# A change to a kernel

A Trainium2 kernel in Tile. Each change is traced through the code before it is run; then its result is given, and at the end why.

## The inputs

From the reference program:

~~~python
D_MODEL = 1024
BATCH = 1
SEQ = 256
DEPTH = 2
GRID_W = 64
CTX_LEN = 256
MIX_WIDTH = D_MODEL
M_HEADS = 4
M_DV = MIX_WIDTH // (2 * M_HEADS)
M_DK = M_DV // 2
M_CHUNK = 128
A_HEADS = 8
A_KV_HEADS = 2
A_GROUP = A_HEADS // A_KV_HEADS
A_DH = (MIX_WIDTH - M_HEADS * M_DV) // A_HEADS
Q_BLOCK = 128
ROPE_THETA = 10000.0
D_FF = ((8 * D_MODEL // 3 + 127) // 128) * 128
N_EXPERTS = 8
TOP_K = 2
D_FF_EXPERT = 7 * D_MODEL // 2
EPS = 1e-6
SPLIT_SIZES = (M_HEADS * M_DK, M_HEADS * M_DK, M_HEADS * M_DV, M_HEADS * M_DV, 4 * M_HEADS,
               A_HEADS * A_DH, A_KV_HEADS * A_DH, A_KV_HEADS * A_DH)
D_IN = sum(SPLIT_SIZES)
kernel_name = 'hybrid_mlstm_gqa_moe_dit_prefix'
_drawn_inputs = setup_inputs
def setup_inputs(seed: int = 0) -> dict:
    key = jax.random.key(seed)
    ks = jax.random.split(key, 26)
    D = D_MODEL
    n_dense = (DEPTH + 1) // 2
    n_moe = DEPTH // 2
    def nrm(k, shape, scale):
        return jax.random.normal(k, shape, jnp.float32) * scale
    f_bias = jnp.linspace(3.0, 6.0, M_HEADS, dtype=jnp.float32)
    mlstm_gate_b = jnp.concatenate([
        nrm(ks[8], (DEPTH, M_HEADS), 0.1),
        f_bias + nrm(ks[9], (DEPTH, M_HEADS), 0.1),
        nrm(ks[10], (DEPTH, M_HEADS), 0.1),
        f_bias + nrm(ks[11], (DEPTH, M_HEADS), 0.1)], axis=-1)
    return {
        'x': nrm(ks[0], (BATCH, SEQ, D), 1.0),
        'c': nrm(ks[1], (BATCH, D), 1.0),
        'ctx': nrm(ks[2], (BATCH, CTX_LEN, D), 1.0),
        'c_ctx': nrm(ks[3], (D,), 1.0),
        'ada_w': nrm(ks[4], (DEPTH, D, 6 * D), 0.5 * D ** -0.5),
        'ada_b': nrm(ks[5], (DEPTH, 6 * D), 0.02),
        'norm1_w': 1.0 + nrm(ks[6], (DEPTH, D), 0.02),
        'norm2_w': 1.0 + nrm(ks[7], (DEPTH, D), 0.02),
        'w_in': nrm(ks[12], (DEPTH, D, D_IN), D ** -0.5),
        'mlstm_gate_b': mlstm_gate_b,
        'mlstm_norm_w': 1.0 + nrm(ks[13], (DEPTH, M_HEADS * M_DV), 0.02),
        'q_norm_w': 1.0 + nrm(ks[14], (DEPTH, A_DH), 0.02),
        'k_norm_w': 1.0 + nrm(ks[15], (DEPTH, A_DH), 0.02),
        'w_out': nrm(ks[16], (DEPTH, MIX_WIDTH, D), MIX_WIDTH ** -0.5),
        'ffn_w_gate': nrm(ks[17], (n_dense, D, D_FF), D ** -0.5),
        'ffn_w_up': nrm(ks[18], (n_dense, D, D_FF), D ** -0.5),
        'ffn_w_down': nrm(ks[19], (n_dense, D_FF, D), D_FF ** -0.5),
        'moe_router': nrm(ks[20], (n_moe, D, N_EXPERTS), D ** -0.5),
        'moe_w_gate': nrm(ks[21], (n_moe, N_EXPERTS, D, D_FF_EXPERT), D ** -0.5),
        'moe_w_up': nrm(ks[22], (n_moe, N_EXPERTS, D, D_FF_EXPERT), D ** -0.5),
        'moe_w_down': nrm(ks[23], (n_moe, N_EXPERTS, D_FF_EXPERT, D), D_FF_EXPERT ** -0.5),
        'final_norm_w': 1.0 + nrm(ks[24], (D,), 0.02),
    }
def setup_inputs(seed=0):
    import zlib
    import numpy as np
    out = dict(_drawn_inputs(seed))
    spreads = {}
    factors = {'norm1_w': 3.885,
     'norm2_w': 4.067,
     'mlstm_norm_w': 6.29,
     'q_norm_w': 8.0,
     'k_norm_w': 8.0,
     'final_norm_w': 2.856}
    for name, (base, spread) in spreads.items():
        noise = np.random.default_rng([zlib.crc32(name.encode()), seed]).standard_normal(out[name].shape)
        drawn = base * np.exp(spread * noise) if base else spread * noise
        out[name] = jnp.asarray(drawn.astype(out[name].dtype))
    for name, factor in factors.items():
        out[name] = (out[name] * factor).astype(out[name].dtype)
    return out
~~~

## The kernel

This version passes the check below. Parts that the changes do not touch are left out, as marked.

~~~python
import math
from contextlib import ExitStack
import numpy as np
import concourse.bass as bass
from concourse import mybir
from concourse._compat import with_exitstack
F32 = mybir.dt.float32
F32R = mybir.dt.float32r
BF = mybir.dt.bfloat16
I32 = mybir.dt.int32
AF = mybir.ActivationFunctionType
ALU = mybir.AluOpType
AX = mybir.AxisListType
PSUM = bass.MemoryType.PSUM
D = 1024
KT = 8
TOK = 512
CTX = 256
EPS = 1e-6
NFF = 22
FCUT = 24
FE = 3584
NE = 8
BIG = 1e30
NRAW = 2
NWH = 5
UB = 4
# ... lines 28 to 35 stand in the diff
NRW = (8, 8)
UNITS = ["g", "k0", "k1", "q0", "q1", "v0", "v1", "v2", "v3",
         "ak", "a0", "o0", "a1", "a2", "a3", "av", "o1", "o2", "o3"]
NU = len(UNITS)
HEAD = 3
ORDER = [0, 1, 4, 5, 2, 6, 7, 3]
TAIL = 3
TAILD = 3
C_ID = 0
C_COS = 128
C_SIN = 384
# ... lines 47 to 57 left out
def tile_hybrid(ctx: ExitStack, tc, a, tap=None):
    nc = tc.nc
    tap = tap or (lambda *_: None)
# ... lines 61 to 63 left out
    psum = [PS.enter_context(tc.tile_pool(name="psum", bufs=1, space=PSUM)), dict(mm=4, ax=4)]
    def ps(tag="ax", dt=F32, name=None):
        return psum[0].tile([128, 512], dt, tag=tag, name=name or f"ps_{tag}", bufs=psum[1][tag])
    def weave(*streams):
        live = [[t, i, g, dt] for i, (g, t, dt) in enumerate(streams)]
# ... lines 69 to 76 left out
    def run(g):
        for _ in g:
            pass
    def step(g, n=1):
        for _ in range(n):
# ... lines 82 to 88 left out
    PA = pa.enter_context(tc.tile_pool(name="pa", bufs=1, side="right", reuse_waits="tile"))
# ... lines 90 to 103 left out
    class Stream:
        def __init__(self, src):
            self.src, self.raw, self.w, self.ahead = src, [], [], 0
        def load(self, p):
            while len(self.raw) <= min(p, self.src.shape[0] - 1):
                t = PW.tile([128, 1024], F32, tag="raw", name="raw", bufs=NRAW)
                nc.sync.dma_start(t, self.src[len(self.raw)])
                self.raw.append(t)
        def ensure(self, p):
            while len(self.w) <= min(p, self.src.shape[0] - 1):
                self.load(len(self.w) + self.ahead)
# ... lines 115 to 117 left out
                act.activation(h, raw, AF.Copy)
                dve.tensor_sub(l, raw, h)
                self.w.append((h, l))
        def tile(self, i):
            self.ensure(i // 8 + 1)
            s = slice(i % 8 * 128, (i % 8 + 1) * 128)
            return [w[:, s] for w in self.w[i // 8]]
    stream = Stream(a["ws"])
    ident = sml[:, 158:286]
# ... lines 127 to 135 left out
    def late_consts():
# ... lines 137 to 139 left out
        dve.tensor_copy(identb, ident)
# ... lines 141 to 152 left out
    def ada(layer, part, pool, tag, n, bufs):
# ... lines 154 to 157 left out
        def load(k):
# ... lines 159 to 164 left out
        def products(o, k, row, first, last):
            for kt in range(KT):
                g = kt % 4
                t, z = w[k][kt * n // KT], kt % (KT // n) * 256
                pe.matmul(o[32 * g:32 * g + 32, 0:256], cz[:, kt, 16 - 2 * row:48 - 2 * row], t[:, z:z + 256],
                          start=(first and kt < 4), stop=(last and kt >= 4), tile_position=(0, 32 * g))
        def sums(o, ks):
            row = P1.tile([128, 256], F32, tag="u", name="adarow", bufs=UB)
            act.activation(row, o[:, 0:256], AF.Copy)
            o = ps("ax", name="adas")
            for i in range(2):
                pe.transpose(o[:, i * 128:(i + 1) * 128], row[:, i * 128:(i + 1) * 128], ident)
# ... lines 177 to 187 left out
        for i, (_, products, sums, k) in enumerate(todo):
            if k == 0:
                o = ps("ax", name="ada")
# ... lines 191 to 199 left out
    def square_add(acc, k, lo, hi=TOK):
        if k == 0:
            act.activation(acc[:, lo:hi], x[k][:, lo:hi], AF.Square)
        else:
            sq = PA.tile([128, TOK], F32, tag="sc", name="sq", bufs=4)
# ... lines 205 to 208 left out
    def rsqrt(pool, v, out, tag):
        n = v.shape[1]
        t = pool.tile([128, n], I32, tag=tag + "t", name="rst", bufs=2)
        y = pool.tile([128, n], F32, tag=tag + "y", name="rsy", bufs=2)
        u = t.bitcast(F32)
        dve.tensor_scalar(t, v.bitcast(I32), 1, None, op0=ALU.logical_shift_right)
        dve.tensor_scalar(y.bitcast(I32), t, -1.0, float(0x5F3759DF), op0=ALU.mult, op1=ALU.add)
        for i in range(3):
            dve.tensor_mul(u, y, y)
            dve.scalar_tensor_tensor(u, u, -0.5, v, op0=ALU.mult, op1=ALU.mult)
            dve.scalar_tensor_tensor(out if i == 2 else y, u, 1.5, y, op0=ALU.add, op1=ALU.mult)
    HALVES = ((0, 256, 1), (256, 512, 0))
    class Stats:
        def __init__(self, acc):
            self.acc, self.b = acc, None
# ... lines 224 to 227 left out
                self.b = ps("ax", name="rbc")
            s = ps("ax", name="ss")
# ... lines 230 to 235 left out
        def spread(self, lo, hi):
            t0, t1 = lo // 128, hi // 128
            for t in range(t0, t1):
                pe.matmul(self.b[:, t * 128:(t + 1) * 128], self.r[:, t - t0:t - t0 + 1].to_broadcast([128, 128]),
                          ident, start=True, stop=True)
# ... lines 241 to 253 left out
    def modulated(A, b, layer, which, halves, ks=range(KT)):
# ... lines 255 to 284 left out
                o[u] = ps("mm", name="mm")
# ... lines 286 to 293 left out
            o[u] = ps("mm", name="mm")
# ... lines 295 to 301 left out
                o[u] = ps("mm", name="mm")
# ... lines 303 to 308 left out
    def mixer(layer, pool, extra):
# ... lines 310 to 316 left out
        first = gemm(units(UNITS[:HEAD]), hp, lambda *z: evacs[0](*z), KT, head=HEAD, halves=not full)
        for _ in range(KT - 1 if full else 2 * KT - 1):
# ... lines 319 to 321 left out
        def tile(name, shape, tag=None, bufs=1, dt=F32):
            return M.tile(shape, dt, name=name, tag=tag or name, bufs=bufs)
        gt = tile("gt", [128, TOK])
# ... lines 325 to 350 left out
        def evac(key, o, *_):
# ... lines 352 to 364 left out
                    pt = ps("ax", name="vT")
# ... lines 366 to 371 left out
            elif key[0] == "a":
# ... lines 373 to 375 left out
                sq = PA.tile([128, TOK], F32, tag="sc", name="sq", bufs=4)
                act.activation(sq[:, lo:], o[:, lo:], AF.Square)
                def sums():
                    if not ssq:
                        ssq.append(ps("ax", name="ssq"))
                    if i == 4:
                        pe.matmul(ssq[0][0:32, :], cs[:, C_SEL - 128 + 32:C_SEL - 128 + 64], sq, start=True, stop=False,
                                  tile_position=(0, 0))
# ... lines 384 to 429 left out
            pt = ps("ax", name="gT")
# ... lines 431 to 453 left out
        def mlstm_head(h):
# ... lines 455 to 457 left out
            for d in range(2):
                r = 32 * d + h
                U = ps("ax", name="U")
# ... lines 461 to 469 left out
                for masked in (False, True):
# ... lines 471 to 475 left out
                    for s in range(4):
                        ts = [t for t in sees(d, s) if (t == s) == masked]
                        for t0, t1 in runs_of(ts):
                            oo = off[d, s, t0]
                            act.activation(Et[:, oo:oo + (t1 - t0) * 128], U[:, t0 * 128:t1 * 128], AF.Exp,
                                           scale=-1.0, bias=gc[:, s, d, h:h + 1])
                    yield
            for ss in ((0,), (1,), (2, 3)):
                p = ps("mm", name="S")
# ... lines 485 to 500 left out
                    op = ps("ax", name="O")
# ... lines 502 to 529 left out
            pt = ps("ax", name="hT")
# ... lines 531 to 545 left out
            pt = ps("ax", name="qkT")
# ... lines 547 to 557 left out
            pt = ps("ax", name="qkr")
# ... lines 559 to 568 left out
                b = ps("ax", name="qb")
# ... lines 570 to 574 left out
                rp = ps("ax", name="rp")
# ... lines 576 to 587 left out
        def attend(j):
            op = None
            segs = ([(0, 2)] if full else []) + [(2, 4)]
            for t0, ns in segs:
                PT = {}
                n = ns * 128
                for hv in range(2):
# ... lines 595 to 603 left out
                                sp[0] = ps("mm", name="sc")
                            s_ = sp[0][:, t * 256:(t + 1) * 256]
                        else:
                            s_ = ps("mm", name="sc")
# ... lines 608 to 614 left out
                    for t in range(2):
# ... lines 616 to 618 left out
                        q = ps("ax", name="pT")
                        for s in range(ns):
                            pe.transpose(q[:, s * 128:(s + 1) * 128], p[:, s * 128:(s + 1) * 128], ident)
                        src = q[:, :n].rearrange("p (s t) -> p s t", s=ns)
                        dst = pt[:, :, t * 128:(t + 1) * 128]
# ... lines 624 to 628 left out
                    op = ps("ax", name="av")
# ... lines 630 to 638 left out
        done = []
# ... lines 640 to 654 left out
        def projections(keys):
            yield from gemm(units(keys), hp, evac, KT)
            flush()
            done.append(True)
        def at():
            while not set(qa_keys) <= ready:
                yield
            yield from qk_norm()
            for j in range(4):
                yield from attend(j)
# ... lines 665 to 668 left out
        run(gg)
        run(qv)
        flush()
        rest = projections(UNITS[9:])
        weave(*zip((rest, ml(), at(), extra), *STEPS[layer]))
    def add_gated(layer, i, m, o, lo, hi):
        for c0, c1, j in HALVES:
            if lo <= c0 < hi:
                dve.scalar_tensor_tensor(x[m][:, c0:c1], o[:, c0:c1], mod(layer, i, j)[:, m:m + 1], x[m][:, c0:c1],
                                         op0=ALU.mult, op1=ALU.add)
# ... lines 679 to 683 left out
    def bridge(p, tail, acc, layer, which, g):
# ... lines 685 to 687 left out
        nxt = base[0] // 8
        step(p, tail)
        stream.ensure(nxt)
        step(p)
        S.sums(0, CTX)
        stream.ensure(nxt + 1)
# ... lines 694 to 696 left out
        run(p)
        stream.ensure(nxt + 2)
# ... lines 699 to 707 left out
    def ffn(acc):
        with tc.tile_pool(name="ff", bufs=1, reuse_waits="tile") as FF:
            f_rhs = [[], []]
            hold = {}
            def evac(key, o, *_):
                kind, m = key
                if kind == "g":
                    s = PA.tile([128, TOK], F32, tag="sc", name="sg", bufs=4)
# ... lines 716 to 722 left out
                act.activation(H, f, AF.Copy)
                dve.tensor_sub(L, f, H)
                f_rhs[m // 11].append((H, L))
            def evac_d(key, o, lo, hi):
                half, m = key
                add_gated(0, 5, m, o, lo, hi)
                if half == 1:
# ... lines 730 to 733 left out
            down = lambda i: [(0, (i, m)) for m in range(KT)]
            yield from gemm(gu[:FCUT], hp, evac, KT, head=HEAD, halves=True)
            yield from gemm(down(0), f_rhs[0], evac_d, 11)
            yield from gemm(gu[FCUT:], hp, evac, KT)
            yield from gemm(down(1), f_rhs[1], evac_d, 11, head=HEAD, tail=TAILD)
    a0, mx = ExitStack(), ExitStack()
    A0 = a0.enter_context(tc.tile_pool(name="a0", bufs=1))
    def mixer_pool(name, before=None):
# ... lines 742 to 748 left out
    load, products, sums = ada(0, 0, lambda: A0, "a0", 1, 6)
    load(0)
    stream.load(1)
    load(1)
    load(2)
    stream.load(2)
    for k in range(3, 6):
        load(k)
# ... lines 757 to 763 left out
    def products0(k):
        o = ps("ax", name="ada")
# ... lines 766 to 770 left out
    for k in range(KT):
# ... lines 772 to 774 left out
        if k + 6 < KT:
            load(k + 6)
        sums(row, [k])
        for j in range(2):
            dve.scalar_tensor_tensor(A[:, k, j:j + 1], mod(0, 1, j)[:, k:k + 1], 1.0, n1[:, 0, k:k + 1],
                                     op0=ALU.add, op1=ALU.mult)
# ... lines 781 to 786 left out
    run(g)
    mx.close()
    acc = [new_acc()]
    p = project(0, 0, acc)
    acc2 = []
    g = ffn(acc2)
    bridge(p, TAIL, acc, 0, 1, g)
    p, g = g, mixer(1, mixer_pool("mix1"), adas(lambda: mx.pool, (1, 1), (1, 2)))
    bridge(p, TAILD, acc2, 1, 0, g)
    run(g)
# ... lines 797 to 807 stand in the diff
                i = len(self.t) % sum(NRW)
# ... lines 809 to 815 stand in the diff
            self.issue(self.n)
            return self.t[self.n - n:self.n]
        def done(self, left):
# ... lines 819 to 827 stand in the diff
    wr0 = P1.tile([128, KT, NE], F32, name="wr0")
    nc.gpsimd.dma_start(wr0, a["router"])
    step(p, HEAD)
    g2 = RW.tile([128, D], F32, name="g2")
    g2c = mod(1, 5, 0)
    for c in range(2):
        o = ps("ax", name="g2p")
        for q in range(4):
            k = 4 * c + q
            pe.matmul(o[:, q * 128:(q + 1) * 128], g2c[:, k:k + 1].to_broadcast([128, 128]), ident,
                      start=True, stop=True)
        act.activation(g2[:, c * 512:(c + 1) * 512], o, AF.Copy)
    zb = RW.tile([128, 512], BF, name="zb")
    nc.gpsimd.memset(zb, 0.0)
    scale, shift = (RW.tile([128, KT], F32, name=n) for n in ("scale", "shift"))
    dve.scalar_tensor_tensor(scale, mod(1, 4, 0), 1.0, n2[:, 1, :], op0=ALU.add, op1=ALU.mult)
# ... lines 844 to 846 left out
    dve.tensor_mul(wr[:, :, 0:NE], wr0, scale.unsqueeze(2).to_broadcast([128, KT, NE]))
    o = ps("ax", name="lc")
    for k in range(KT):
        pe.matmul(o[:, 0:NE], shift[:, k:k + 1].to_broadcast([128, 128]), wr0[:, k, :], start=(k == 0), stop=(k == KT - 1))
    lc = RW.tile([128, NE], F32, name="lc")
    act.activation(lc, o[:, 0:NE], AF.Copy)
    def logits(ks):
        for k in ks:
            g = 32 * (k % 4)
            last = pe.matmul(lg[g:g + 32, 0:256], wr[:, k, :], x[k][:, 256:], start=(k < 4), stop=(k >= 4),
                             tile_position=(0, g))
        return last.ins
    step(p, KT - HEAD + 2)
    lg = ps("mm", name="lg")
    logits(range(4))
    run(p)
# ... lines 863 to 865 left out
    loader.issue(sum(NRW))
    RS = ctx.enter_context(tc.tile_pool(name="rs", bufs=1, reuse_waits="tile"))
    xt = RS.tile([128, 2, D], F32, name="xt")
    ht = RS.tile([128, 2, D], F32, name="ht")
    behind_lg = logits(range(4, KT))
    lgs = P1.tile([128, 256], F32, tag="u", name="lgs", bufs=UB)
    act.activation(lgs, lg[:, 0:256], AF.Copy)
    rms = RS.tile([128, 2], F32, name="rms")
    with tc.issue_after(behind_lg):
        o = ps("ax", name="ss")
# ... lines 876 to 878 left out
        dve.tensor_scalar(v[:, 0:2], o[:, 0:2], 1.0 / D, EPS, op0=ALU.mult, op1=ALU.add)
        rsqrt(P1, v[:, 0:2], rms, "n2")
        lg = ps("mm", name="lgT")
        for t in range(2):
            behind_lg = pe.transpose(lg[:, t * 128:(t + 1) * 128], lgs[:, t * 128:(t + 1) * 128], ident).ins
    def idle(n):
        o = ps("mm", name="idle")
        for _ in range(n):
            pe.matmul(o, zb[:, 0:128], zb, start=True, stop=True)
    with tc.issue_after(behind_lg):
        for t in range(2):
            for c in range(2):
                s = slice(c * 512, (c + 1) * 512)
                p = ps("ax", name="xT")
                for q in range(4):
                    pe_last = pe.transpose(p[:, q * 128:(q + 1) * 128], x[4 * c + q][:, 256 + t * 128:384 + t * 128], ident)
                behind_th = act.activation(ht[:, t, s], p, AF.Copy).ins
                last = pe_last.ins
        with tc.issue_after(last):
            idle(WARM[0])
    sm = lambda n, dt=F32: RS.tile([128, 2, NE], dt, name=n)
    col = lambda n: RS.tile([128, 2], F32, name=n)
    bc = lambda c: c.unsqueeze(2).to_broadcast([128, 2, NE])
    i8 = sml[:, 414:422].unsqueeze(1).to_broadcast([128, 2, NE])
    l0 = sm("l0")
    dve.tensor_reduce(l0, lg[:, 0:256].rearrange("p (t g r) -> p t r g", t=2, g=4)[:, :, 0:NE, :], axis=AX.X, op=ALU.add)
    dve.tensor_mul(l0, l0, bc(rms))
    dve.tensor_add(l0, l0, lc.unsqueeze(1).to_broadcast([128, 2, NE]))
    def pick(src, n):
        m, c = col(n + "m"), col(n + "i")
        o = sm(n + "o")
        dve.reduce_max(m, src, axis=AX.X)
        dve.tensor_tensor(o, src, bc(m), ALU.is_lt)
        dve.scalar_tensor_tensor(o, o, 16.0, i8, op0=ALU.mult, op1=ALU.add)
# ... lines 913 to 917 left out
    dve.scalar_tensor_tensor(l1, o1, -3.0e38, l0, op0=ALU.mult, op1=ALU.add)
# ... lines 919 to 922 left out
    rk = ps("mm", name="rk")
    pe.matmul(rk[:, 0:NE], ltri, selb[:, 0, :], start=True, stop=True)
    pe.matmul(rk[:, NE:2 * NE], ltri, selb[:, 1, :], start=True, stop=False)
    pe.matmul(rk[:, NE:2 * NE], onesb, selb[:, 0, :], start=False, stop=True)
    pe.matmul(rk[:, 2 * NE:3 * NE], onesb, selb[:, 0, :], start=True, stop=False)
    with tc.issue_after(pe.matmul(rk[:, 2 * NE:3 * NE], onesb, selb[:, 1, :], start=False, stop=True).ins):
        idle(WARM[1])
    cnt = RS.tile([128, NE], F32, name="cnt")
    third0 = RS.tile([128, 1], I32, name="third0")
    dve.tensor_copy(cnt, rk[:, 2 * NE:3 * NE])
    dve.tensor_scalar(third0, cnt[:, 0:1], 64.0, None, op0=ALU.is_gt)
    pos = sm("pos")
    dve.tensor_scalar(pos, sel, -4096.0, 4096.0, op0=ALU.mult, op1=ALU.add)
    dve.tensor_add(pos, pos, rk[:, 0:2 * NE].rearrange("p (t e) -> p t e", t=2))
# ... lines 937 to 943 stand in the diff
                                             op0=ALU.is_equal, op1=ALU.mult).ins
        g = XP.tile([128, KT, SLOTS], F32, tag="G", name="G", bufs=2)
        for n in range(2):
            p = ps("ax", name="ga")
            for q in range(4):
                k = 4 * n + q
                for t in range(2):
                    pe.matmul(p[:, q * SLOTS:(q + 1) * SLOTS], ht[:, t, k * 128:(k + 1) * 128], ohr[:, t, :],
                              start=(t == 0), stop=(t == 1))
            for q in range(4):
                k, z = 4 * n + q, p[:, q * SLOTS:(q + 1) * SLOTS]
                if q % 2:
                    dve.tensor_scalar(g[:, k, :], z, scale[:, k:k + 1], shift[:, k:k + 1], op0=ALU.mult, op1=ALU.add)
                else:
# ... lines 958 to 963 stand in the diff
        oht = ohts.pop(0)
        ohts.append(oht)
        dve.tensor_copy(oht[0:SLOTS], p[0:SLOTS, 0:256].rearrange("p (t c) -> p t c", t=2))
        return g, oht
    def scatter(y, oht, wcol):
        ye = XP.tile([128, D], F32, tag="ye", name="ye", bufs=1)
        for s in range(3):
            yc = XP.tile([128, 512], F32, tag="yc", name="yc", bufs=2)
            act.activation(yc[0:64, :], y[s][64:128, :], AF.Copy)
            for n in range(2):
                dve.tensor_add(ye[32 * s:32 * s + 32, n * 512:(n + 1) * 512], y[s][32 * n:32 * n + 32, :],
                               yc[32 * n:32 * n + 32, :])
        z = slice(0, SLOTS)
        dve.tensor_mul(ye[z], ye[z], g2[z])
        act.activation(yh[z], ye[z], AF.Copy)
        dve.tensor_sub(yl[z], ye[z], yh[z])
        def add():
            for n in range(2):
                s = slice(n * 512, (n + 1) * 512)
                for t in range(2):
                    p = ps("ax", name="scat")
                    pe.matmul(p, oht[:, t, :], yh[:, s], start=True, stop=False)
                    pe.matmul(p, oht[:, t, :], yl[:, s], start=False, stop=True)
# ... lines 987 to 996 stand in the diff
                    if first:
                        with c.Else():
                            zero(s)
                else:
                    behind[0] = body(s).ins
        def up(b, g, st, consume):
            w = load.take(KT)
            o = {s: ps("mm", name="up") for s in GROUPS}
            for k0, k1 in zip(UPS, UPS[1:]):
                def body(s):
                    for k in range(k0, k1):
                        for c in range(4):
                            last = pe.matmul(o[s][32 * c:32 * c + 32, 0:SC], g[:, k, 32 * s:32 * s + 32],
                                             w[k][:, c * SC:(c + 1) * SC], start=(k == 0), stop=(k == KT - 1),
                                             tile_position=(0, 32 * c))
                        if s == GROUPS[-1]:
                            load.done(KT - 1 - k)
                    return last
                def zero(s):
                    for c in range(4):
                        pe.matmul(o[s][32 * c:32 * c + 32, 0:SC], zb[:, 0:32], zb[:, 0:SC], start=True, stop=True,
                                  tile_position=(0, 32 * c))
                groups(b, body, zero, k0 == 0)
                if k1 == KT:
                    for s in GROUPS:
                        consume(s, o[s])
                yield
        def down(b, y, e):
            w = {}
            for i0, i1 in zip(DOWNS, DOWNS[1:]):
                for i, t in enumerate(load.take(i1 - i0)):
                    w[i0 + i] = t
                def body(s):
                    for i in range(i0, i1):
                        for par in range(2):
# ... lines 1032 to 1038 stand in the diff
                            load.done(i1 - 1 - i)
                    return last
                def zero(s):
                    for r in range(0, 128, 32):
                        pe.matmul(y[s][r:r + 32, :], zb[:, 0:32], zb, start=True, stop=True, tile_position=(0, r),
# ... lines 1044 to 1049 stand in the diff
                for q in range(4):
                    c = min(128, SC - q * 128)
                    pe.transpose(pt[0:c, q * 128:(q + 1) * 128], hid[s][:, q * 128:q * 128 + c], ident)
                act.activation(e[s][:, 12 * st:12 * st + 12, :], pt[:, 0:384].rearrange("p (q c) -> p q c", c=32), AF.Copy)
                dve.tensor_copy(e[s][64 * st:64 * st + 64, 24:28, :],
                                pt[0:64, 384:512].rearrange("p (q c) -> p q c", c=32))
        pending = None
        nxt = first
        for b in range(len(blocks)):
            (g, oht), nxt = nxt, None
            e = [XP.tile([128, 28, 32], F32, tag=f"e{s}", name=f"e{s}", bufs=1) for s in range(3)]
            hid = {}
            for st in range(2):
                sg = {}
                def gate(s, o):
                    sg[s] = XP.tile([128, SC], F32, tag="sg", name="sg", bufs=3)
                    act.activation(sg[s], o[:, 0:SC], AF.Silu)
                def product(s, o):
                    hid[st, s] = XP.tile([128, SC], F32, tag="hid", name="hid", bufs=3)
                    dve.tensor_mul(hid[st, s], sg[s], o[:, 0:SC])
                u = up(b, g, st, gate)
                step(u)
                if st:
                    with tc.issue_after(behind[0]):
                        turn([hid[0, i] for i in range(3)], e, 0)
                run(u)
                u = up(b, g, st, product)
                for _ in range(2):
                    if not st and pending:
                        with tc.issue_after(behind[0]):
# ... lines 1080 to 1099 stand in the diff
    XP = ctx.enter_context(tc.tile_pool(name="xp", bufs=1, side="right", reuse_waits="tile"))
    yh, yl = (XP.tile([128, D], F32R, name=n) for n in ("yh", "yl"))
    ohts = [XP.tile([128, 2, 128], F32R, name=f"oht{i}") for i in range(2)]
    for z in (yh, yl, *(o.rearrange("p t c -> p (t c)") for o in ohts)):
        with tc.issue_after(behind_th):
            act.activation(z[SLOTS:128, :], zb[SLOTS:128, 0:1].to_broadcast([128 - SLOTS, z.shape[1]]), AF.Copy)
# ... lines 1106 to 1111 stand in the diff
    first = prepare(blocks[0][0])
    with tc.issue_after(behind_oh[0]), tc.issue_after(behind_th):
        grid = lambda n, dt=F32: RS.tile([128, NE, NE], dt, name=n)
        key, rank, turns = (RS.tile([128, NE], F32, name=n) for n in ("key", "rank", "turns"))
        ahead, mine = grid("ahead"), grid("mine")
        rows = lambda v: v.unsqueeze(1).to_broadcast([128, NE, NE])
        cols = lambda v: v.unsqueeze(2).to_broadcast([128, NE, NE])
        e8 = sml[:, 414:422]
        dve.scalar_tensor_tensor(key, cnt, 16.0, e8, op0=ALU.mult, op1=ALU.subtract)
        dve.tensor_scalar(key[:, 0:1], key[:, 0:1], -1.0, -1.0e6, op0=ALU.mult, op1=ALU.add)
        dve.tensor_tensor(ahead, rows(key), cols(key), ALU.is_gt)
        dve.tensor_reduce(rank, ahead, axis=AX.X, op=ALU.add)
        dve.tensor_tensor(mine, cols(sml[:, 422:430]), rows(rank), ALU.is_equal)
        def by_turn(out, v):
            g = RS.tile([128, NE, NE], F32, tag="byt", name="byt", bufs=2)
            dve.tensor_mul(g, mine, rows(v))
            dve.tensor_reduce(out, g, axis=AX.X, op=ALU.add)
        number = RS.tile([128, NE], I32, name="number")
# ... lines 1130 to 1132 left out
        third = RS.tile([128, NE], I32, name="third")
# ... lines 1134 to 1139 left out
        dve.tensor_scalar(e3, e2, 1.0, None, op0=ALU.add)
        dve.reciprocal(rg, e3)
        dve.tensor_mul(e2, e2, rg)
        we, w2 = sm("we"), sm("w2")
        dve.tensor_mul(we, o1, bc(rg))
        dve.tensor_mul(w2, o2, bc(e2))
        dve.tensor_add(we, we, w2)
        for t in range(2):
            by_turn(wet[:, t, :], we[:, t, :])
        cmx = RS.tile([128, 1], F32, name="cmx")
        ovf = RS.tile([128, 1], I32, name="ovf")
        dve.reduce_max(cmx, cnt, axis=AX.X)
        dve.tensor_scalar(ovf, cmx, float(SLOTS), None, op0=ALU.is_gt)
    for p in range(1, NE):
# ... lines 1154 to 1162 stand in the diff
                pe1 = RS.tile([128, 2, 1], F32, name="pe1")
                we1 = RS.tile([128, 2, 1], F32, name="we1")
                dve.tensor_copy(pe1, pos[:, :, bass.ds(e, 1)])
# ... lines 1166 to 1188 stand in the diff
    c[:, C_ID:C_ID + 128] = np.eye(128)
    t = np.arange(256)
    inv = (10000.0 ** (-np.arange(16, dtype=np.float32) / 16)).astype(np.float32)
    ang = np.concatenate([(t // 64).astype(np.float32)[:, None] * inv,
                          (t % 64).astype(np.float32)[:, None] * inv], axis=-1)
    f = (p % 64) // 2
    c[:, C_COS:C_COS + 256] = np.cos(ang).T[f]
    c[:, C_SIN:C_SIN + 256] = np.sin(ang).T[f]
    for j in range(0, 128, 2):
        c[j + 1, C_ROT + j] = -1.0
        c[j, C_ROT + j + 1] = 1.0
# ... lines 1200 to 1213 left out
def _units():
# ... lines 1215 to 1227 left out
    for i in range(4):
        o[f"v{i}"] = off["mv"] + 128 * i + r
        o[f"o{i}"] = off["mo"] + 128 * i + r
        o[f"a{i}"] = off["aq"] + np.concatenate([64 * i + r[:64], 64 * (4 + i) + r[:64]])
# ... lines 1232 to 1234 left out
def _tiles(w, head):
    K, M = w.shape
    t = w.reshape(K // 128, 128, M // 128, 128).transpose(2, 0, 1, 3)
    return np.concatenate([t[:head].swapaxes(0, 1).reshape(-1, 128, 128), t[head:].reshape(-1, 128, 128)])
def layout(i):
    i = {k: np.asarray(v) for k, v in i.items()}
    o = {}
    xa = np.concatenate([i["ctx"][0], i["x"][0]], axis=0)
    o["xT"] = np.ascontiguousarray(xa.T.reshape(8, 128, 512).transpose(1, 0, 2))
    o["cT"] = np.ascontiguousarray(np.stack([i["c"][0], i["c_ctx"]], -1).reshape(8, 128, 2).transpose(1, 0, 2))
    o["adab"] = np.ascontiguousarray(i["ada_b"].reshape(2, 48, 128).transpose(2, 0, 1))
    o["n1"] = np.ascontiguousarray(i["norm1_w"].reshape(2, 8, 128).transpose(2, 0, 1))
    o["n2"] = np.ascontiguousarray(i["norm2_w"].reshape(2, 8, 128).transpose(2, 0, 1))
    o["mn"] = np.ascontiguousarray(i["mlstm_norm_w"].reshape(2, 4, 128).transpose(2, 0, 1))
# ... lines 1249 to 1253 left out
    o["qn"] = np.ascontiguousarray(np.tile(i["q_norm_w"], (1, 2)).T)
    o["kn"] = np.ascontiguousarray(np.tile(i["k_norm_w"], (1, 2)).T)
    c = _consts()
    o["small"] = np.concatenate([o.pop(n).reshape(128, -1) for n in ("cT", "adab", "n1", "n2", "mn", "gb", "qn", "kn")]
                                + [c[:, :128], np.tile(np.concatenate([np.arange(128), np.arange(8), TURNS]), (128, 1))],
                                axis=1).astype(np.float32)
    o["consts"] = np.ascontiguousarray(c[:, 128:])
    o["ada"] = np.ascontiguousarray(i["ada_w"].reshape(2, 8, 128, 3, 2, 8, 128).transpose(0, 3, 5, 2, 1, 4, 6)
                                    ).reshape(2, 3, 8, 128, 2048)
    un = _units()
    win = np.zeros((2, 1024, NU * 128), np.float32)
    for n, u in enumerate(UNITS):
# ... lines 1266 to 1269 left out
    rows = np.concatenate([np.arange(512)] + [np.concatenate([512 + 64 * j + r, 512 + 64 * (4 + j) + r])
                                              for j in range(4)])
    rows = rows.reshape(8, 128)[ORDER].reshape(-1)
    wout = i["w_out"][:, rows, :]
    gu = np.stack([i["ffn_w_gate"][0].reshape(1024, NFF, 128), i["ffn_w_up"][0].reshape(1024, NFF, 128)], axis=2)
    gu = gu.reshape(1024, -1)
    down = i["ffn_w_down"][0].reshape(2, 1408, 1024)
    ws = [_tiles(win[0], HEAD), _tiles(wout[0], HEAD), _tiles(gu[:, :FCUT * 128], HEAD), _tiles(down[0], 0),
          _tiles(gu[:, FCUT * 128:], 0), _tiles(down[1], HEAD), _tiles(win[1], HEAD), _tiles(wout[1], HEAD)]
    ws = np.concatenate(ws).reshape(-1, 8, 128, 128).transpose(0, 2, 1, 3)
    o["ws"] = np.ascontiguousarray(ws).reshape(-1, 128, 1024)
    o["router"] = np.ascontiguousarray(i["moe_router"][0].reshape(8, 128, 8).transpose(1, 0, 2))
    for s, n in (("mg", "moe_w_gate"), ("mu", "moe_w_up")):
        w = i[n][0].reshape(8, 8, 128, 4, 2, SC).transpose(0, 4, 1, 2, 3, 5)
        o[s] = np.ascontiguousarray(w).reshape(8, 2, 8, 128, 4 * SC)
# ... lines 1285 to 1292 stand in the diff
    import concourse.bacc as _bacc
    import concourse.tile as _tile
    from concourse.bass_utils import run_bass_kernel_spmd as _run
    nc = _bacc.Bacc("TRN2", target_bir_lowering=False, num_devices=1)
    arrays, args = {}, {}
    for name, v in layout(inputs).items():
        arrays[f"in_{name}_dram"] = v
        args[name] = nc.dram_tensor(f"in_{name}_dram", v.shape, mybir.dt.from_np(v.dtype), kind="ExternalInput").ap()
    args["out"] = nc.dram_tensor("out_0_dram", (256, 1024), F32, kind="ExternalOutput").ap()
    with _tile.TileContext(nc) as tc:
        tile_hybrid(tc, args)
    r = _run(nc, [arrays], core_ids=[0])
    return r.results[0]["out_0_dram"].reshape(1, 256, 1024)
~~~

## The check

Each version is built for the chip and then run in the instruction-level simulator with its race detector on. The run must end, and the outputs must be finite and agree with the reference within bounds. A version can fail by a data race, a semaphore race, a deadlock, NaN or inf, wrong values, a read of memory that it has not written, or a refusal by the build. The simulator fills memory that was never written with NaN and refuses most reads of bytes that still belong to an earlier tile. Tile gives a tile its slot at its first write; tiles of one tag take their slots in the order in which the code first writes them, while other ready work may be reordered; a deadlock over slots is found when the kernel is built.

## Change 1, to the kernel above

~~~diff
--- before.py
+++ after.py
@@ -28,8 +28,10 @@
 EB = 2
 SLOTS = 96
 GROUPS = (0, 2, 1)
-WARM = (16, 4)
+WARM = (16, 4, 8)
 UPS, DOWNS = (0, 4, 8), (0, 4, 6, 10, 14)
+LASTS = ((0, 3, 7), (0, 4, 6, 7))
+LAST_GROUPS = (2, 0, 1)
 TURNS = (7, 0, 1, 6, 2, 5, 3, 4)
 SC = 448
 STEPS = (((0, 1, 56, 30), (7.5, 3.2, 2.2, 4.6)), ((0, 1, 45, 20), (6, 2.2, 2.2, 4.6)))
@@ -797,11 +799,12 @@
     mx.close()
     RW = ctx.enter_context(tc.tile_pool(name="rw", bufs=1, reuse_waits="tile"))
     class Ahead:
-        def __init__(self, blocks):
+        def __init__(self, blocks, halves=False):
             self.src, self.t, self.n = [], [], 0
-            for up, down in blocks:
+            for i, (up, down, half) in enumerate(blocks):
                 for st in range(2):
                     self.src += [(lambda up=up, w=w, st=st, k=k: up(w, st, k), 4 * SC) for w in range(2) for k in range(KT)]
+                down = half if halves and i == len(blocks) - 1 else down
                 self.src += [(lambda down=down, c=c: down(c), 2048) for c in range(14)]
         def issue(self, upto):
             while len(self.t) < min(upto, len(self.src)):
@@ -809,7 +812,10 @@
                 pool, n = (RW, NRW[0]) if i < NRW[0] else (RX, NRW[1])
                 t = pool.tile([128, 2048], F32, tag="raw", name="rawe", bufs=n)
                 src, c = self.src[len(self.t)]
-                nc.sync.dma_start(t[:, 0:c], src())
+                src, dst = src(), t[:, 0:c]
+                if len(src.shape) == 3:
+                    dst = dst.rearrange("p (i c) -> p i c", i=2)
+                nc.sync.dma_start(dst, src)
                 self.t.append(t)
         def take(self, n):
             self.n += n
@@ -819,9 +825,10 @@
             self.issue(self.n - left + sum(NRW))
     def weights(e):
         return (lambda w, st, k: a[("mg", "mu")[w]][bass.ds(e(), 1), st, k].squeeze(0),
-                lambda c: a["md"][bass.ds(e(), 1), c].squeeze(0))
+                lambda c: a["md"][bass.ds(e(), 1), c // 2, :, :, c % 2].squeeze(0),
+                lambda c: a["md"][bass.ds(e(), 1), c % 7, :, c // 7].squeeze(0))
     turn_of = []
-    loader = Ahead([weights(lambda: 0)] + [weights(lambda p=p: turn_of[p - 1]) for p in range(1, NE)])
+    loader = Ahead([weights(lambda: 0)] + [weights(lambda p=p: turn_of[p - 1]) for p in range(1, NE)], True)
     acc = [new_acc()]
     p = project(1, CTX, acc)
     loader.issue(NRW[0])
@@ -937,7 +944,7 @@
     tap("pos", pos)
     iota = sml[:, 286:414]
     behind_oh = [None]
-    def prepare(poscol):
+    def prepare(poscol, last=False):
         oh, ohr = (XP.tile([128, 2, SLOTS], F32, tag=n, name=n, bufs=1) for n in ("oh", "ohr"))
         for t in range(2):
             behind_oh[0] = dve.tensor_scalar(ohr[:, t, :], iota[:, 0:SLOTS], poscol(t), rms[:, t:t + 1],
@@ -958,6 +965,18 @@
                     act.activation(g[:, k, :], z, AF.Identity, scale=scale[:, k:k + 1], bias=shift[:, k:k + 1])
         for t in range(2):
             dve.tensor_scalar(oh[:, t, :], iota[:, 0:SLOTS], poscol(t), None, op0=ALU.is_equal)
+        if last:
+            oht = XP.tile([128, 3, 2, 128], F32R, name="ohx")
+            for s in range(3):
+                z = XP.tile([128, 512], F32, tag="sg", name="ohz", bufs=3)[:, 0:256].rearrange("p (t c) -> p t c", t=2)
+                for t in range(2):
+                    dve.tensor_copy(z[:, t, :].rearrange("p (j c) -> p j c", j=4),
+                                    oh[:, t, 32 * s:32 * s + 32].unsqueeze(1).to_broadcast([128, 4, 32]))
+                p = ps("ax", name="ohT")
+                for t in range(2):
+                    pe.transpose(p[:, t * 128:(t + 1) * 128], z[:, t, :], ident)
+                act.activation(oht[:, s], p[:, 0:256].rearrange("p (t c) -> p t c", t=2), AF.Copy)
+            return g, oht
         p = ps("ax", name="ohT")
         for t in range(2):
             pe.transpose(p[0:SLOTS, t * 128:(t + 1) * 128], oh[:, t, :], ident)
@@ -987,10 +1006,38 @@
                     dve.scalar_tensor_tensor(xt[:, t, s], p, wcol(t), xt[:, t, s], op0=ALU.mult, op1=ALU.add)
                 yield
         return add()
+    def split_last(y, n):
+        u, h, l = {}, {}, {}
+        for s in LAST_GROUPS:
+            u[s] = XP.tile([128, 512], F32, tag="sg", name="lu", bufs=3)
+            h[s] = yl[:, 512:] if s == 2 else XP.tile([128, KT * SLOTS], F32R, tag="G", name="lh", bufs=2)[:, 0:512]
+            l[s] = (yh[:, 0:512], yh[:, 512:], yl[:, 0:512])[s]
+        for i, s in enumerate(LAST_GROUPS):
+            dve.tensor_mul(u[s], y[s], g2[:, n * 512:(n + 1) * 512])
+            act.activation(h[s], u[s], AF.Copy)
+            for z in {0: (), 1: LAST_GROUPS[0:1], 2: LAST_GROUPS[1:]}[i]:
+                dve.tensor_sub(l[z], u[z], h[z])
+        return h, l
+    def finish(n, half, oht, wcol):
+        h, l = half
+        if not n:
+            xf_tiles()
+        p = [ps("ax", name="scat") for _ in range(2)]
+        for some in (LAST_GROUPS[0:2], LAST_GROUPS[2:]):
+            for t in range(2):
+                for z in some:
+                    pe.matmul(p[t], oht[:, z, t, :], h[z], start=(z == LAST_GROUPS[0]), stop=False)
+                    pe.matmul(p[t], oht[:, z, t, :], l[z], start=False, stop=(z == LAST_GROUPS[2]))
+        s = slice(n * 512, (n + 1) * 512)
+        for t in range(2):
+            dve.scalar_tensor_tensor(xt[:, t, s], p[t], wcol(t), xt[:, t, s], op0=ALU.mult, op1=ALU.add)
+            act.activation(xf[t][n], xt[:, t, s], AF.Square, accum_out=vn[:, t, n:n + 1])
+        for t in range(2):
+            dve.tensor_mul(xf[t][n], xt[:, t, s], fn[:, s])
     def experts(blocks, load, first, flag=None):
         behind, flags = [None], [flag(0)] if flag else None
-        def groups(b, body, zero, first):
-            for s in GROUPS:
+        def groups(b, body, zero, first, order=GROUPS):
+            for s in order:
                 if s == 2 and flags:
                     with tc.If(flags[b] > 0) as c:
                         body(s)
@@ -1032,7 +1079,7 @@
                             for n in range(2):
                                 r = 32 * (2 * par + n)
                                 last = pe.matmul(y[s][r:r + 32, :], e[s][:, 2 * i + par, :],
-                                                 w[i][:, par * 1024 + n * 512:par * 1024 + (n + 1) * 512],
+                                                 w[i][:, n * 1024 + par * 512:n * 1024 + (par + 1) * 512],
                                                  start=(i == 0), stop=(i == 13), tile_position=(0, r),
                                                  skip_group_check=True)
                         if s == GROUPS[-1]:
@@ -1044,6 +1091,36 @@
                                   skip_group_check=True)
                 groups(b, body, zero, i0 == 0)
                 yield
+        def down_last(b, e, finish):
+            for n in range(2):
+                y = [ps(("y", "mm")[n], name="y") for _ in range(3)]
+                w = {}
+                for i0, i1 in zip(LASTS[n], LASTS[n][1:]):
+                    for i, t in enumerate(load.take(i1 - i0)):
+                        w[i0 + i] = t
+                    def body(s):
+                        for i in range(i0, i1):
+                            for j in range(4):
+                                r = 32 * j
+                                last = pe.matmul(y[s][r:r + 32, :], e[s][:, 4 * i + j, :], w[i][:, j * 512:(j + 1) * 512],
+                                                 start=(i == 0), stop=(i == 6), tile_position=(0, r),
+                                                 skip_group_check=True)
+                            if s == LAST_GROUPS[-1]:
+                                load.done(i1 - 1 - i)
+                        return last
+                    def zero(s):
+                        for r in range(0, 128, 32):
+                            pe.matmul(y[s][r:r + 32, :], zb[:, 0:32], zb, start=True, stop=True, tile_position=(0, r),
+                                      skip_group_check=True)
+                    groups(b, body, zero, i0 == 0, LAST_GROUPS)
+                    if n and i0 == 0:
+                        with tc.issue_after(behind[0]):
+                            finish(0, half)
+                    yield
+                half = split_last(y, n)
+            with tc.issue_after(behind[0]):
+                idle(WARM[2])
+                finish(1, half)
         def turn(hid, e, st):
             for s in GROUPS:
                 pt = ps("ax", name="hT")
@@ -1080,20 +1157,25 @@
                             step(pending)
                     step(u)
                 run(u)
-            y = [ps("y", name="y") for _ in range(3)]
-            u = down(b, y, e)
+            last = flag and b == len(blocks) - 1
+            if last:
+                u = down_last(b, e, lambda n, half: finish(n, half, oht, blocks[b][1]))
+            else:
+                y = [ps("y", name="y") for _ in range(3)]
+                u = down(b, y, e)
             step(u)
             with tc.issue_after(behind[0]):
                 turn([hid[1, i] for i in range(3)], e, 1)
             step(u, 2)
             if b + 1 < len(blocks):
                 with tc.issue_after(behind[0]):
-                    nxt = prepare(blocks[b + 1][0])
+                    nxt = prepare(blocks[b + 1][0], flag and b + 1 == len(blocks) - 1)
                     if flags:
                         flags.append(flag(b + 1))
             run(u)
-            pending = scatter(y, oht, blocks[b][1])
-        run(pending)
+            pending = None if last else scatter(y, oht, blocks[b][1])
+        if pending:
+            run(pending)
     p1.close()
     PS.close()
     psum[:] = ctx.enter_context(tc.tile_pool(name="psum2", bufs=1, space=PSUM, reuse_waits="tile")), dict(mm=3, ax=2, y=3)
@@ -1106,6 +1188,12 @@
     with tc.issue_after(behind_th):
         for t in range(2):
             act.activation(xt[:, t, :], ht[:, t, :], AF.Copy)
+    fn = XP.tile([128, D], F32, name="fn")
+    xf = []
+    def xf_tiles():
+        a_ = XP.tile([128, D], F32, tag="ye", name="xf", bufs=1)
+        xf[:] = [[a_[:, 0:512], a_[:, 512:]], [XP.tile([128, 512], F32, tag="yc", name="xf", bufs=2) for _ in range(2)]]
+    vn = RS.tile([128, 2, 2], F32, name="vn")
     post, wet = sm("post"), sm("wet")
     blocks = [((lambda t, p=p: (post if p else pos)[:, t, p:p + 1]), (lambda t, p=p: wet[:, t, p:p + 1]))
               for p in range(NE)]
@@ -1154,9 +1242,27 @@
         turn_of.append(nc.values_load(number[0:1, p:p + 1], engines=(mybir.EngineType.SP,), min_val=0, max_val=NE - 1))
     def flag(p):
         return nc.values_load((third if p else third0)[0:1, p:p + 1], engines=(mybir.EngineType.PE,), min_val=0, max_val=1)
+    nc.gpsimd.dma_start(fn, bass.AP(tensor=a["fn"].tensor, offset=a["fn"].offset, ap=[[0, 128], [1, D]]))
     experts(blocks, loader, first, flag)
+    v = RS.tile([128, 2], F32, name="fv")
+    r = RS.tile([128, 2], F32, name="fr")
+    def final():
+        dve.tensor_scalar(v, vn[:, :, 0], 1.0 / D, EPS, op0=ALU.mult, op1=ALU.add)
+        dve.scalar_tensor_tensor(v, vn[:, :, 1], 1.0 / D, v, op0=ALU.mult, op1=ALU.add)
+        rsqrt(RS, v, r, "fin")
+        for t in range(2):
+            for n in range(2):
+                z = xf[t][n]
+                if n:
+                    dve.tensor_scalar(z, z, r[:, t:t + 1], None, op0=ALU.mult)
+                else:
+                    act.activation(z, z, AF.Copy, scale=r[:, t:t + 1])
+                (nc.scalar, nc.sync)[n].dma_start(a["out"][t * 128:(t + 1) * 128, n * 512:(n + 1) * 512], z)
+    final()
     over = nc.values_load(ovf[0:1, 0:1], min_val=0, max_val=1)
     with tc.If(over > 0):
+        for z in (yh, yl):
+            act.activation(z[SLOTS:128, :], zb[SLOTS:128, 0:1].to_broadcast([128 - SLOTS, D]), AF.Copy)
         with tc.For_i(0, 2, 1):
             dve.tensor_scalar(pos, pos, -float(SLOTS), None, op0=ALU.add)
             with tc.For_i(0, NE, 1) as e:
@@ -1166,23 +1272,13 @@
                 dve.tensor_copy(we1, we[:, :, bass.ds(e, 1)])
                 block = (lambda t: pe1[:, t, :], lambda t: we1[:, t, :])
                 experts([block], Ahead([weights(lambda: e)]), prepare(block[0]))
-    fn = XP.tile([128, D], F32, tag="gt", name="fn", bufs=1)
-    nc.gpsimd.dma_start(fn, bass.AP(tensor=a["fn"].tensor, offset=a["fn"].offset, ap=[[0, 128], [1, D]]))
-    v = RS.tile([128, 2], F32, name="fv")
-    r = RS.tile([128, 2], F32, name="fr")
-    vn = RS.tile([128, 2, 2], F32, name="vn")
-    for n in range(2):
+        xf_tiles()
         for t in range(2):
-            sq = XP.tile([128, 512], F32, tag="sg", name="fsq", bufs=3)
-            act.activation(sq, xt[:, t, n * 512:(n + 1) * 512], AF.Square, accum_out=vn[:, t, n:n + 1])
-    dve.tensor_add(v, vn[:, :, 0], vn[:, :, 1])
-    dve.tensor_scalar(v, v, 1.0 / D, EPS, op0=ALU.mult, op1=ALU.add)
-    rsqrt(RS, v, r, "fin")
-    for t in range(2):
-        for n in range(2):
-            s = slice(n * 512, (n + 1) * 512)
-            dve.scalar_tensor_tensor(xt[:, t, s], xt[:, t, s], r[:, t:t + 1], fn[:, s], op0=ALU.mult, op1=ALU.mult)
-            (nc.sync, nc.scalar)[n].dma_start(a["out"][t * 128:(t + 1) * 128, s], xt[:, t, s])
+            for n in range(2):
+                s = slice(n * 512, (n + 1) * 512)
+                act.activation(xf[t][n], xt[:, t, s], AF.Square, accum_out=vn[:, t, n:n + 1])
+                dve.tensor_mul(xf[t][n], xt[:, t, s], fn[:, s])
+        final()
 def _consts():
     c = np.zeros((128, C_ALL), np.float32)
     p = np.arange(128)
@@ -1285,8 +1381,8 @@
     r = np.arange(128)
     tiles = [g * 2 * SC + st * SC + q * 128 + r for st in range(2) for q in range(3) for g in range(4)]
     tiles += [g * 2 * SC + (r // 64) * SC + 384 + r % 64 for g in range(4)]
-    w = i["moe_w_down"][0][:, np.concatenate(tiles)].reshape(8, 14, 2, 128, 1024).transpose(0, 1, 3, 2, 4)
-    o["md"] = np.ascontiguousarray(w).reshape(8, 14, 128, 2048)
+    w = i["moe_w_down"][0][:, np.concatenate(tiles)].reshape(8, 7, 2, 2, 128, 2, 512).transpose(0, 1, 4, 5, 2, 3, 6)
+    o["md"] = np.ascontiguousarray(w).reshape(8, 7, 128, 2, 2, 1024)
     o["fn"] = np.ascontiguousarray(i["final_norm_w"].reshape(1, 1024))
     return o
 def kernel(**inputs):
~~~

### Trace

1. The diff, in order.
 - Constants: `WARM` gains a third entry; `LASTS` and `LAST_GROUPS` are new.
 - `Ahead`: three-way `weights`, `halves`, 3-D sources. Touches the `raw` slots and `a["md"]`.
 - `prepare(last)`: tile `ohx` [128,3,2,128], `ohz` on tag `sg`, PSUM `ax`.
 - `split_last`/`finish`: tags `sg`, `G`, `ye`, `yc`, tiles `yh`, `yl`, `xt`, `vn`, two `ax` banks.
 - `groups` takes an order; `down` gets a new column index.
 - `down_last`: PSUM tags `y` then `mm`, then `idle`.
 - `experts` selects the last block.
 - `fn`, `xf`, `vn` are made early; `final()` runs before the overflow branch, and again inside it.
 - `layout`: `md` becomes (8,7,128,2,2,1024).

2. Does the `md` layout match both readers? The reshape axes are (e, 7, i2, par, p, n, 512); the transpose gives (e, 7, p, n, i2, par, 512). The ordinary reader takes `[c // 2, :, :, c % 2]`, so p, n, (par,512). Column `n * 1024 + par * 512` is right. The half reader takes `[c % 7, :, c // 7]`, so p, i2, (par,512). Block j at `j * 512` has j = 2*i2+par. The hidden tile is 4*i+j = 2*(2i+i2)+par, equal to the old 2*i+par. For i=0, 3, 6, the tiles are 0-3, 12-15, 24-27. The index closes.

3. Do the shapes fit the DMA? After `squeeze(0)` both down sources are [128,2,1024], and the destination is rearranged with i=2 to [128,2,1024]. The `up` source stays 2-D [128,1792] against `t[:, 0:1792]`. Closed.

4. Are weight slots reused too early? The last block takes 3+4 then 4+2+1, 14 in total. `load.done(i1 - 1 - i)` runs when `s == LAST_GROUPS[-1]` (1), the last group, and outside the `If`. For n=0, i=0: left=2, so `load.done` asks for one slot past 16 only after all readers of tile 0 are traced, and by then no load is left to issue. The ordinary `down` still ends on `GROUPS[-1]` = 1. Closed.

5. Is `e` read before the second `turn`? `step(u)` traces only i 0..2 of n=0, tiles 0..11. `turn(..., 0)` wrote exactly those, `12 * st:12 * st + 12` for st=0. Tiles 12..27 include the shared 24..27, whose upper half st=1 writes; they are first read at i=3, after `turn([hid[1, i]...], e, 1)`. The 3 in `LASTS[0]` closes it.

6. PSUM. Slots are mm=3, ax=2, y=3. For n=0, `y` takes the banks of block 6, whose reads sit in `scatter`, traced earlier. For n=1, three `mm` banks follow the products' reads. Each quadrant r=32j has its own group, start at i=0, stop at i=6. The Trainium skill on PSUM says `first_mm` clears the bank over the quadrants written, so four column tiles do not clear one another. For s=2 with the flag off, `zero` writes all 128 rows once, and later chunks skip. No row is unwritten.

7. Can `idle(WARM[2])` deadlock? It needs an `mm` slot held by n=1's y. That slot is freed by `dve.tensor_mul(u[s], y[s], ...)`, which needs `sg` slots freed by n=0's subtractions. It needs `G` slots only for the later h, freed by the matmuls of `finish(0)`, traced in n=1's first step. None follows `idle`. No cycle.

8. `split_last` slots. h[2]=`yl[:,512:]`, l[0]=`yh[:,0:512]`, l[1]=`yh[:,512:]`, l[2]=`yl[:,0:512]`: disjoint. h[0] and h[1] take two `G` slots of 768 words; g of block 6 and g of block 7 are both fully read by then. i=1 subtracts z=2; i=2 subtracts z=0 and 1, each after its h. `yh` and `yl` were last read by block 6's four `add` pieces; the printed part shows them stepped in block 7's st=0, though the full inner loop is left out. Tile orders these overlaps.

9. Arithmetic. y[s] row 32j+c is partial j of slot 32s+c. `ohz` repeats oh's 32 columns four times; its transpose has row 32j+c = membership of slot 32s+c. The K=128 matmul sums the four partials and scatters. `g2` was written on all 128 rows. The group starts on h[2] and stops on l[1], with p[0] and p[1] in separate banks. Both operands are F32R, each written by ScalarE or VectorE as F32R. Legal and right.

10. Tag `sg` in `prepare(last)`: called in block 6 after `step(u, 2)`, when block 6's gate tiles have been read by `product`. Three `ohz` of 256 columns are written in full before their transposes. `oh` is complete first. `prepare` is asked for last exactly at b+1=7, when flag is given. Closed.

11. Final norm. `xf_tiles` runs at `finish(0)`; `ye` gives token half 0, two `yc` give half 1, freed by `scatter` of block 6. `fn` is DMAed before `experts`. Square writes `xf` and `vn[:, t, n]`, then the multiply overwrites `xf` with xt*fn. v = vn0/D+EPS, then +vn1/D: EPS enters once. Multiplying by r gives the normed value.

12. The overflow branch. Rows 96..127 of `yh` and `yl` are dirty after the last block; the branch zeroes them before `experts`, and `ohts` rows stay zero since `ohx` is separate. There flag is None, so `last` is falsy, and `halves` is left False, so `Ahead` uses `down`. `ye` and `yc` are reused there only after the first output DMAs have read them, so the second write of `out` follows the first even if DRAM were untracked. Closed.

13. Space. XP in bytes: yh+yl 8192, ohts 2048, oh+ohr 1536, G 6144, ye 4096, yc 4096, e 10752, sg 6144, hid 5376, fn 4096, ohx 3072 = 55552. `fn` replaces `gt`, and `sg` was already 2048 through `fsq`, so growth is 3072. RW visible: raw 65536, g2 4096, zb 1024, scale, shift and lc 96 = 70752. RX is 65536. RS has xt+ht 16384 and about 2560 in small padded tiles. sml is 1720. The sum is about 212504 against about 208 KiB. Is anything else live then? `wr`, `ltri`, `onesb` and the modulation tile are all read before `p1.close()`, but their pools are left out, so the exact total cannot be formed. The printed lines show a fit, with a thin margin; this stays the main risk.

14. Names and closures. The lambda `finish(n, half, oht, blocks[b][1])` resolves to the outer `finish` and runs within the same b. `half` is set at n=0 before its use at n=1. `body` keeps its own local `last`. Closed.

15. Weighing. Layout, slot order, PSUM groups and initialisation all close. The riskiest new access is the read of `e[s][:, 4 * i + j, :]` around the second `turn`, closed by `LASTS[0] = (0, 3, 7)`. The remaining doubt is a build refusal over SBUF space, which the printed lines do not establish. A pass is expected.

Verdict before the run: it passes the check (chance of passing: 77 in 100).

### Result

The version passed the check. It also gave the right result on a Trainium2 chip.

## Why change 1 passed

A near version read memory that it had not written, or went out of bounds:

~~~text
RuntimeError: Attempt to read data for sbuf tensor e0_13875 (id: 1594) accessed memory that's potentially conflicting with
  - e0_13018 (line 1137, id: 1522)
~~~

From that version to this one:

~~~diff
--- before.py
+++ after.py
@@ -31,5 +31,5 @@
 WARM = (16, 4, 8)
 UPS, DOWNS = (0, 4, 8), (0, 4, 6, 10, 14)
-LASTS = ((0, 4, 7), (0, 4, 6, 7))
+LASTS = ((0, 3, 7), (0, 4, 6, 7))
 LAST_GROUPS = (2, 0, 1)
 TURNS = (7, 0, 1, 6, 2, 5, 3, 4)
~~~

The easiest place to break is the last block's first down chunk. `step(u)` runs before `turn([hid[1, i] for i in range(3)], e, 1)`, so that chunk may read only what `turn(..., 0)` wrote: `e[s][:, 12 * st:12 * st + 12, :]` with st=0, hidden tiles 0 to 11.

`down_last` reads `e[s][:, 4 * i + j, :]`, four tiles per `i`. With `LASTS[0] = (0, 3, 7)` the chunk covers i=0 to 2 and its highest tile is 4*2+3 = 11. Tile 12 is first read at i=3, after the second `turn` has been traced.

The near version had `(0, 4, 7)`: i=3 read tiles 12 to 15 before any write to them in this block's `e`. Those bytes still belonged to the previous block's tile of the same tag, which has `bufs=1`. The message says so, naming `e0_13875` against `e0_13018`. That these are blocks 7 and 6 is likely, as is the flag being off, since group 2 stands first in `LAST_GROUPS` yet `e0` is named.

The ordinary `down` may start with `(0, 4, ...)` because it reads `2 * i + par`, reaching only tile 7. The rule comes from the code's trace order; the simulator's refusal of bytes of an earlier tile comes from the statement of the check.

The trace in hindsight. The forecast was right. Step 5 decided it: it found that the first chunk reads tiles 0 to 11 and credited the 3 in `LASTS[0]`, which is exactly what the near version's run shows.

Step 5 has one false phrase: `turn(..., 0)` "wrote exactly those". It also writes `e[s][64 * st:64 * st + 64, 24:28, :]`, that is, partitions 0 to 63 of tiles 24 to 27. The conclusion stands.

Step 13 recounts correctly, XP at 55552 and the total at 212504, but it rested on an estimated 2560 for small tiles and on left-out pools. The pass settles that the build found room, not that total. Step 8 is wrong to call the inner loop left out: the kernel and the diff together print it whole. It calls `step(pending)` twice in st=0, and `add` yields once per `n`, so it has two pieces, each with both token halves, not four. Both pieces are therefore traced before `split_last`, and the conclusion of step 8 stands.

To carry over. When a change regroups a loop so that each trip reads more tiles, as from `2 * i + par` to `4 * i + j`, recompute the highest tile read by each chunk traced before the second producer, and compare it with what the first producer wrote.
